# A change to a kernel

A Trainium2 kernel in Tile. Each change is traced through the code before it is run; then its result is given, and at the end why.

## The inputs

From the reference program:

~~~python
D_MODEL = 1024
BATCH = 1
SEQ = 256
DEPTH = 2
CTX_LEN = 256
GRID_W = 64
M_WIDTH = D_MODEL // 2
M_HEAD_DIM = 128
M_HEADS = M_WIDTH // M_HEAD_DIM
N_WIDTH = D_MODEL - M_WIDTH
N_HEAD_DIM = 64
N_HEADS = N_WIDTH // N_HEAD_DIM
MIX_WIDTH = M_WIDTH + N_WIDTH
G_COLS = 4 * M_HEADS
Q_COLS = 2 * M_WIDTH + N_WIDTH
KV_COLS = 2 * M_WIDTH + G_COLS + 2 * N_WIDTH
N_IN = Q_COLS + KV_COLS
CONV_WIDTH = 3
CHUNK = 128
WIN_H = 8
WIN_W = 16
ROPE_AXIS_DIM = M_HEAD_DIM // 2
ROPE_BASE = 10000.0
N_EXPERTS = 16
N_GROUPS = 4
EXPERTS_PER_GROUP = N_EXPERTS // N_GROUPS
TOP_K = 2
MOE_D_FF = 512
NORM_EPS = 1e-6
F_BIAS_LO = 3.0
F_BIAS_HI = 6.0
kernel_name = "hybrid_mlstm_natten_grouped_moe_dit"
_drawn_inputs = setup_inputs
def setup_inputs(seed: int = 0) -> dict:
    key = jax.random.key(seed)
    ks = jax.random.split(key, 24)
    f32 = jnp.float32
    def nrm(k, shape, s):
        return jax.random.normal(k, shape, f32) * s
    gate_base = jnp.concatenate([jnp.zeros((M_HEADS,), f32), jnp.linspace(F_BIAS_LO, F_BIAS_HI, M_HEADS),
                                 jnp.zeros((M_HEADS,), f32), jnp.linspace(F_BIAS_LO, F_BIAS_HI, M_HEADS)])
    return {
        "x": nrm(ks[0], (BATCH, SEQ, D_MODEL), 1.0),
        "c": nrm(ks[1], (BATCH, D_MODEL), 1.0),
        "ctx": nrm(ks[2], (BATCH, CTX_LEN, D_MODEL), 1.0),
        "c_ctx": nrm(ks[3], (D_MODEL,), 1.0),
        "ada_w": nrm(ks[4], (DEPTH, D_MODEL, 6 * D_MODEL), 0.5 * D_MODEL ** -0.5),
        "ada_b": nrm(ks[5], (DEPTH, 6 * D_MODEL), 0.02),
        "norm1_w": 1.0 + nrm(ks[6], (DEPTH, D_MODEL), 0.02),
        "w_in": nrm(ks[7], (DEPTH, D_MODEL, N_IN), D_MODEL ** -0.5),
        "conv_w": nrm(ks[8], (DEPTH, CONV_WIDTH, 2 * M_WIDTH), CONV_WIDTH ** -0.5),
        "conv_b": nrm(ks[9], (DEPTH, 2 * M_WIDTH), 0.02),
        "gate_b": gate_base[None, :] + nrm(ks[10], (DEPTH, G_COLS), 0.1),
        "mnorm_w": 1.0 + nrm(ks[11], (DEPTH, M_WIDTH), 0.02),
        "rpb": nrm(ks[12], (DEPTH, N_HEADS, 2 * WIN_H - 1, 2 * WIN_W - 1), 0.1),
        "w_out": nrm(ks[13], (DEPTH, MIX_WIDTH, D_MODEL), MIX_WIDTH ** -0.5),
        "norm2_w": 1.0 + nrm(ks[14], (DEPTH, D_MODEL), 0.02),
        "router_w": nrm(ks[15], (D_MODEL, N_EXPERTS), D_MODEL ** -0.5),
        "router_b": nrm(ks[16], (N_EXPERTS,), 0.01),
        "exp_w1": nrm(ks[17], (DEPTH, N_EXPERTS, D_MODEL, MOE_D_FF), D_MODEL ** -0.5),
        "exp_w3": nrm(ks[18], (DEPTH, N_EXPERTS, D_MODEL, MOE_D_FF), D_MODEL ** -0.5),
        "exp_w2": nrm(ks[19], (DEPTH, N_EXPERTS, MOE_D_FF, D_MODEL), MOE_D_FF ** -0.5),
        "final_norm_w": 1.0 + nrm(ks[20], (D_MODEL,), 0.02),
    }
def setup_inputs(seed=0):
    import zlib
    import numpy as np
    out = dict(_drawn_inputs(seed))
    spreads = {}
    factors = {'norm1_w': 8.0, 'conv_b': 44.52, 'mnorm_w': 5.593, 'rpb': 8.0, 'final_norm_w': 8.817}
    for name, (base, spread) in spreads.items():
        noise = np.random.default_rng([zlib.crc32(name.encode()), seed]).standard_normal(out[name].shape)
        drawn = base * np.exp(spread * noise) if base else spread * noise
        out[name] = jnp.asarray(drawn.astype(out[name].dtype))
    for name, factor in factors.items():
        out[name] = (out[name] * factor).astype(out[name].dtype)
    return out
~~~

## The kernel

This version passes the check below. Parts that the changes do not touch are left out, as marked.

~~~python
import itertools
from contextlib import ExitStack
import numpy as np
import concourse.bass as bass
import concourse.tile as tile
from concourse import mybir
from concourse.bass import ds
F32 = mybir.dt.float32
F32R = mybir.dt.float32r
BF = mybir.dt.bfloat16
I32 = mybir.dt.int32
AF = mybir.ActivationFunctionType
# ... lines 13 to 17 left out
D = 1024
KT = D // P
# ... lines 20 to 24 left out
NE = 16
# ... lines 26 to 31 left out
B = 64
# ... lines 33 to 40 left out
def weave(main, fill, per):
    due = 0.0
    for i, _ in enumerate(main):
        due += per(i) if callable(per) else per
        while due >= 1:
            due -= 1
            if next(fill, None) is None:
# ... lines 48 to 64 left out
class Stream:
# ... lines 66 to 72 left out
    def next(self, ahead=None):
        ahead = self.ahead if ahead is None else ahead
# ... lines 75 to 82 left out
class Kernel:
# ... lines 84 to 88 left out
    def constants(self):
        nc, p, a = self.nc, self.pers, self.a
        cc = self.work.tile([P, 2, KT], F32, name="ccol")
        nc.sync.dma_start(cc, a["c_cols"])
        self.svec = p.tile([P, KT, 62], F32, name="svec")
# ... lines 94 to 97 left out
        self.ident = p.tile([P, P], F32, name="ident")
        nc.vector.tensor_scalar(self.ident, jp, 0.0, None, op0=ALU.is_equal)
# ... lines 100 to 120 left out
        slots = self.work.tile([P, 512], F32, name="slots_f", tag="t2", bufs=T2)[:, :P]
        nc.gpsimd.iota(slots, pattern=[[1, P]], base=0, channel_multiplier=0,
                       allow_small_or_imprecise_dtypes=True)
        self.slots = p.tile([P, P], F32, name="slots")
# ... lines 125 to 131 left out
    def router_constants(self):
        nc, p, a = self.nc, self.pers, self.a
        self.rw = p.tile([P, KT, 32], F32, name="rw")
# ... lines 135 to 147 left out
        t = pool.tile([P, 4, 512], F32, name="raw").rearrange("p a b -> p (a b)")
        (queue or self.nc.sync).dma_start(t, src)
        return t.rearrange("p (k n) -> p k n", n=n)
    def split(self, raw, k, n=2):
        pool = self.hilos[self.nhilo % len(self.hilos)]
        self.nhilo += 1
        hi = pool.tile([P, 2, 512], F32R, name="whi")
        lo = pool.tile([P, 2, 512], F32R, name="wlo")
# ... lines 156 to 158 left out
    def ps(self, dt=F32):
        return self.psum.tile([P, 512], dt, name="ps")
# ... lines 161 to 172 left out
    def ada_chunk(self, acc, raws, i, first, last):
        parts = [raw[:, k] for raw in raws for k in range(raw.shape[1])]
        for k in range(KT):
            q = k % 4
            self.nc.tensor.matmul(acc[q * 32:(q + 1) * 32], self.svec[:, k, 30 - 2 * i:62 - 2 * i], parts[k],
                                  start=first and k < 4, stop=last and k >= 4,
                                  tile_position=(0, 32 * q), skip_group_check=True)
    def ada_norm1(self, l, out, raws):
        nc = self.nc
        n1 = self.work.tile([P, KT], F32, name="n1w")
# ... lines 183 to 186 left out
        S = self.pers.tile([P, KT, 2], F32, name=f"n1S{l}")
        A = self.pers.tile([P, KT, 2], F32, name=f"n1A{l}")
        out[l] = (A, S)
        for half in range(2):
            b = self.ada_bias(l, half, 2, 2) if half else b
            for c0 in (0,) if l or half else (0, 256):
# ... lines 193 to 203 left out
                for j in range(m):
                    nc.tensor.matmul(acc[:, 4 * j:4 * j + 4], part[:, j * P:(j + 1) * P], self.selrow[:, 0:4],
                                     start=True, stop=True, skip_group_check=True)
# ... lines 207 to 209 left out
                nc.vector.scalar_tensor_tensor(A[:, k:k + m], p3[:, :, 1], 1.0, bcast(n1[:, k:k + m, None], [P, m, 2]),
# ... lines 211 to 222 left out
        ps = acc
# ... lines 224 to 228 left out
        ps = self.ps()
# ... lines 230 to 254 left out
    def norm1_T(self, r_, use, rows=None):
# ... lines 256 to 258 left out
        for i in range(2):
            r = rows[i] if rows else self.rstd_row(g0 + i)
# ... lines 261 to 263 left out
        for k in range(0, KT, 2):
            pt = self.ps()
            p3 = pt.rearrange("p (j t) -> p j t", j=2)
            for jj in range(2):
                c = (k + jj) % 4 * P
                for i in range(2):
                    nc.tensor.transpose(p3[:, jj, i * P:(i + 1) * P], xs[i][(k + jj) // 4][:, c:c + P], self.ident)
            use(k, p3)
    def norm1_mod(self, l, k, r_, src):
        nc = self.nc
        A, S = self.ada_out[l]
        s = slice(0, 256) if r_ else slice(256, 512)
        hf = self.work.tile([P, 2, 256], F32, name="hf", tag="t2", bufs=T2)
        for jj in range(2):
            a, b = A[:, k + jj, r_:r_ + 1], S[:, k + jj, r_:r_ + 1]
# ... lines 279 to 285 left out
    def proj_T(self, st, tok, evac):
        nc = self.nc
        acc = None
        for k2 in range(4):
            hi, lo = st.next()
            acc = acc or [self.ps() for _ in range(4)]
            for kk in range(2):
                k = k2 * 2 + kk
                for i in range(4):
# ... lines 295 to 298 left out
                    nc.tensor.matmul(o, lo[:, kk, s], self.hh[:, k, tok], start=False, stop=k == KT - 1)
# ... lines 300 to 302 left out
    def proj_tok(self, st, tiles, evac):
        nc = self.nc
        acc = None
        for k2 in range(4):
            hi, lo = st.next()
            acc = acc or {g: self.ps() for g in tiles}
            for kk in range(2):
                k = k2 * 2 + kk
                for g in tiles:
# ... lines 312 to 314 left out
                    nc.tensor.matmul(acc[g], self.hh[:, k, s], lo[:, kk], start=False, stop=k == KT - 1)
# ... lines 316 to 319 left out
    def proj_gates(self, l, out):
        nc = self.nc
        v8 = lambda t: t.rearrange("p a b -> p (a b)")[:, :KT * P].rearrange("p (k m) -> p k m", k=KT)
        w = v8(self.raw.tile([P, 4, 512], F32, name="raw"))
        nc.sync.dma_start(w, self.a["w_gates"][l])
        yield True
        hi = v8(self.hilo.tile([P, 2, 512], F32R, name="whi"))
        lo = v8(self.hilo.tile([P, 2, 512], F32R, name="wlo"))
        nc.scalar.copy(hi, w)
        nc.vector.tensor_tensor(lo, w, hi.bitcast(F32), op=ALU.subtract)
        ps = self.ps()
        out.append(ps)
        for k in range(KT):
            nc.tensor.matmul(ps, hi[:, k], self.hh[:, k], start=k == 0, stop=False)
            nc.tensor.matmul(ps, hi[:, k], self.hl[:, k], start=False, stop=False)
            nc.tensor.matmul(ps, lo[:, k], self.hh[:, k], start=False, stop=k == KT - 1)
            if k == 3:
                yield True
    def conv(self, l, accs, dst, ctx, k_side):
        nc, w = self.nc, self.work
        g0 = 0 if ctx else 1
        Y = []
        for i, ps in enumerate(accs):
# ... lines 343 to 369 left out
    def gates(self, l, got):
        nc, w, m = self.nc, self.work, self.mix
        ps = got[0]
        gb = w.tile([64, 2], F32, name="gb")
        nc.gpsimd.dma_start(gb, self.a["gate_cols"][l])
        I = w.tile([P, 512], F32, name="gI", tag="t2", bufs=T2)[:64]
# ... lines 376 to 385 left out
        I, Fr = I[:R], Fr[:R]
# ... lines 387 to 403 left out
        mm = m.tile([R, 8], F32, name="gm")
        nc.vector.memset(mm, 0.0)
        for c in range(4):
            s = slice(c * P, (c + 1) * P)
            nc.vector.tensor_tensor_scan(M[:, s], a[:, s], a[:, s], mm[:, c:c + 1], op0=ALU.max, op1=ALU.max)
            e = c * P + P - 1
            nc.vector.tensor_tensor(mm[:, c + 1:c + 2], M[:, e:e + 1], b[:, e:e + 1], op=ALU.add)
# ... lines 411 to 418 left out
        nc.vector.tensor_tensor(wf.rearrange("p (c t) -> p c t", c=4), bcast(mm[:, 0:4, None], [R, 4, P]),
# ... lines 420 to 423 left out
        at = w.tile([P, 512], F32, name="gat", tag="t2", bufs=T2)[:64]
# ... lines 425 to 432 left out
        yield "rows"
        pe = self.ps()
        for g in range(4):
            nc.tensor.matmul(pe[:, g * 64:g * 64 + 64], en[:, g * P:(g + 1) * P], self.ident[:64, :64],
                             start=True, stop=True, skip_group_check=True)
            nc.tensor.matmul(pe[:, 256 + g * 64:320 + g * 64], at[:, g * P:(g + 1) * P], self.ident[:64, :64],
                             start=True, stop=True, skip_group_check=True)
# ... lines 440 to 450 left out
        self.G = NM, WI, enm, wold
    def mlstm_head(self, h, lat_only):
        nc, w = self.nc, self.work
        NM, WI, enm, wold = self.G
        rev = lambda ap: ap.rearrange("p (g t) -> p g t", g=2)[:, :, ::-1]
        tiles = (2, 3) if lat_only else (0, 1, 2, 3)
# ... lines 457 to 459 left out
        for d in range(2):
# ... lines 461 to 470 left out
            wt = w.tile([P, 4, 1], F32, name="wtok", bufs=4)
            e = P - 1 if d == 0 else 0
            nc.vector.tensor_copy(wt, dt[:, :, e:e + 1])
            WT.append(wt)
# ... lines 475 to 483 left out
        for g in range(4):
            s = slice(g * P, (g + 1) * P)
            if g in tiles:
                nc.tensor.matmul(pqk[:, s], self.kT[:, h, s], self.qT[:, h, s], start=True, stop=True,
                                 skip_group_check=True)
            nc.tensor.transpose(pk[:, s], self.kT[:, h, s], self.ident)
# ... lines 490 to 497 left out
        for d in range(2):
            dh = d * 4 + h
            pu = self.ps()
            for c in range(3):
                g = ORDER[d][c]
                nc.tensor.matmul(pu[:, c * 129:c * 129 + 129], KW[d][:, g], self.vt[:, g, h], start=True, stop=True,
                                 skip_group_check=True)
# ... lines 505 to 511 left out
        for d in range(2):
            for half in ((1,) if lat_only else (0, 1)):
                po = self.ps()
                for gi in range(2):
# ... lines 516 to 519 left out
                    nc.tensor.matmul(o, DT[d][:, g], self.vt[:, g, h], start=True, stop=not c, skip_group_check=True)
                    if c:
                        nc.tensor.matmul(o, WB[d][:, s], CS[d][:, c - 1], start=False, stop=True,
                                         skip_group_check=True)
# ... lines 524 to 539 left out
    def attention(self, l, tiles, done):
# ... lines 541 to 543 left out
        def scores(g, i):
# ... lines 545 to 548 left out
            if lat and i % 2 == 0:
                self.B = w.tile([P, 64, 4, 4], F32, name="rpbt", tag="t4", bufs=T4)
                src = self.a["rpb_rows"]
                for r2 in range(2):
                    r = (g - 2) * 2 + r2
                    off = src.offset + ((l * 4 + r) * 2 + i // 2) * 127 * 16
                    with self.tc.issue_after(self.powed.ins):
                        nc.gpsimd.dma_start(self.B[r2 * 64:(r2 + 1) * 64].rearrange("p a b c -> p (a b c)"),
# ... lines 557 to 562 left out
            for j in range(2):
                h, S = 2 * i + j, psS[j]
                if lat:
                    bias = self.mixn.tile([P, 4, 64], F32, name="nbias", bufs=2)
                    nc.gpsimd.tensor_tensor(bias, self.B[:, ::-1, :, h % 4].rearrange("p c r -> p r c"), self.winmask,
# ... lines 568 to 576 left out
        def turn(g, i, ps):
            nk = 4 if g >= 2 else 2
            n = nk * P
            out = []
            for j, p in enumerate(ps):
                pT = self.ps()
                for k in range(nk):
                    nc.tensor.transpose(pT[:, k * P:(k + 1) * P], p[:, k * P:(k + 1) * P], self.ident)
                t = self.att.tile([P, 512], F32, name="prT")
                (nc.vector.tensor_copy if j and i % 2 else nc.scalar.copy)(t[:, :n], pT[:, :n])
                out.append(t)
            return out
        def values(g, i, ts):
# ... lines 590 to 593 left out
            for k in range(nk):
                for j in range(2):
                    h, o = 2 * i + j, slice(64 * j, 64 * j + 64)
                    nc.tensor.matmul(pO[o, i * P:(i + 1) * P], self.nv[:, k, h * 64:(h + 1) * 64],
                                     ts[j][:, k * P:(k + 1) * P], start=k == 0, stop=k == nk - 1,
                                     tile_position=(0, 64 * j), skip_group_check=True)
            if i == 3:
# ... lines 601 to 603 left out
                for h in range(8):
                    o = 64 * (h % 2)
                    nc.tensor.matmul(pR[o:o + 64, h // 2 * P:h // 2 * P + P], bcast(rs[:, h:h + 1], [P, 64]), self.ident,
                                     start=True, stop=True, tile_position=(0, o), skip_group_check=True)
                done(g, pO, pR)
        ps, ts = {}, {}
        for u in range(len(units) + 2):
# ... lines 611 to 614 left out
            if 0 <= u - 1 < len(units):
                ts[u - 1] = turn(*units[u - 1], ps.pop(u - 1))
            yield True
    def transposed(self, src, dst_hi, dst_lo, s, full=None):
        nc = self.nc
        n = src.shape[1] // P
        for kg in range(0, n, 4):
            m = min(4, n - kg)
            pt = self.ps()
            for j in range(m):
                nc.tensor.transpose(pt[:, j * P:(j + 1) * P], src[:, (kg + j) * P:(kg + j + 1) * P], self.ident)
            p3 = pt[:, :m * P].rearrange("p (k t) -> p k t", k=m)
# ... lines 627 to 629 left out
    def mixer(self, l):
        nc, tc, a = self.nc, self.tc, self.a
        last = l == DEPTH - 1
        tiles = (2, 3) if last else (0, 1, 2, 3)
        tok = slice(256, 512) if last else slice(0, 512)
        mp = lambda n, side=None: tc.tile_pool(name=f"{n}{l}", bufs=1, side=side, reuse_waits="tile")
        with mp("mixA") as m:
            hh = m.tile([P, KT, 512], F32R, name="hh")
            hl = m.tile([P, KT, 512], F32R, name="hl")
# ... lines 639 to 649 left out
            with tc.tile_pool(name=f"rawF{l}", bufs=2, reuse_waits="tile") as rawF, \
# ... lines 651 to 653 left out
                with ExitStack() as held:
                    for i in (self.yread, *self.lat_done) if l else ():
                        held.enter_context(tc.issue_after(i.ins))
                    self.mixer_front(l, got, pg, st, tok)
            self.raws, self.hilos = [self.raw], [self.hilo]
            with mp("mixN") as mn:
# ... lines 660 to 696 left out
                def mo():
# ... lines 698 to 704 left out
                    mt.extend((m.tile([P, KT, 512], F32R, name="hh"), m.tile([P, KT, 512], F32R, name="hl")))
# ... lines 706 to 731 left out
    def mixer_front(self, l, got, pg, st, tok):
# ... lines 733 to 752 left out
        if l == 0:
# ... lines 754 to 757 left out
            def mod(*ks):
                for k in ks:
# ... lines 760 to 792 left out
        else:
# ... lines 794 to 798 left out
            with self.tc.issue_after(self.modded.ins):
# ... lines 800 to 805 left out
        rows = False
        for _ in q:
            rows = rows or next(gates) == "rows"
        for i, _ in enumerate(k):
            if i == 0:
                next(convs[0])
            for _ in range(l + 1):
                rows = rows or next(gates) == "rows"
        while not rows:
            rows = next(gates) == "rows"
# ... lines 816 to 828 left out
    def out_proj(self, l, tiles, mh, ml, pool):
        nc, w = self.nc, self.a["w_out"]
        st = Stream(self, [w[l, half, q] for half in range(2) for q in range(2)])
        def mm(acc, g, k2, part):
            hi, lo = part
            s = slice(g * P, (g + 1) * P)
            for kk in range(2):
# ... lines 836 to 838 left out
                nc.tensor.matmul(acc, mh[:, k, s], lo[:, kk], start=False, stop=k == KT - 1)
# ... lines 840 to 856 left out
        for k2 in range(4):
            part = st.next()
            acc = acc or {g: self.ps() for g in tiles}
            for g in tiles:
                mm(acc[g], g, k2, part)
# ... lines 862 to 873 left out
        for n, g in enumerate(tiles):
            acc = self.ps()
            for k2 in range(4):
                mm(acc, g, k2, parts[k2])
# ... lines 878 to 898 left out
        if not l:
            with self.tc.issue_after(self.scored.ins):
                self.route_slots(l, 0)
        if l:
            self.acc = [[self.ps() for _ in range(2)] for _ in tiles]
            with self.tc.issue_after(self.scored.ins):
                for i, t in enumerate(tiles):
                    for h in range(2):
                        nc.tensor.matmul(self.acc[i][h], self.ident, self.X[:, t, h * 512:(h + 1) * 512], start=True,
                                         stop=False, skip_group_check=True)
# ... lines 909 to 926 left out
    def norm2_cols(self, l, tiles):
# ... lines 928 to 941 left out
        self.h2T, self.pl, self.scaled = {}, {}, set()
        n2 = m.tile([P, KT], F32, name="n2w")
# ... lines 944 to 947 left out
        for b in range(4):
            nc.tensor.matmul(cols[:, b * 16:b * 16 + 16], self.mods[:, b * P:(b + 1) * P], self.modselr, start=True,
                             stop=True, skip_group_check=True)
        c3 = cols[:, :64].rearrange("p (b i) -> p b i", b=4)
        A = m.tile([P, KT, 2], F32, name="A2c")
        S = m.tile([P, KT, 2], F32, name="S2c")
        for half in range(2):
# ... lines 955 to 957 left out
            nc.vector.scalar_tensor_tensor(A[:, k], c3[:, :, 8 + i:10 + i], 1.0, bcast(n2[:, k, None], [P, 4, 2]),
                                           op0=ALU.add, op1=ALU.mult)
        self.rwA = {}
        for r in kinds:
            self.rwA[r] = m.tile([P, KT, 32], F32, name=f"rwA{r}")
            nc.vector.tensor_tensor(self.rwA[r], self.rw, bcast(A[:, :, r:r + 1], [P, KT, 32]), op=ALU.mult)
        for k in range(KT):
            q = k % 4
            nc.tensor.matmul(cols[32 * q:32 * q + 32, 64:66], self.rw[:, k], S[:, k], start=k < 4, stop=k >= 4,
                             tile_position=(0, 32 * q), skip_group_check=True)
        part = m.tile([P, 2], F32, name="rwS")
        nc.vector.tensor_copy(part, cols[:, 64:66])
        for r in range(2):
            nc.tensor.matmul(cols[:, 128 + r * NE:128 + (r + 1) * NE], bcast(part[:, r:r + 1], [P, P]),
                             self.selrow[:, :NE], start=True, stop=True, skip_group_check=True)
# ... lines 973 to 981 left out
    def norm2_turn(self, g, kg):
        nc = self.nc
        pt = self.ps()
        for j in range(4):
            k = kg * 4 + j
            nc.tensor.transpose(pt[:, j * P:(j + 1) * P], self.X[:, g, k * P:(k + 1) * P], self.ident)
        hT = self.work.tile([P, 4, P], F32, name="h2T", tag="t2", bufs=T2)
        self.turned = (nc.scalar.copy if kg else nc.vector.tensor_copy)(hT, pt.rearrange("p (k t) -> p k t", k=4))
        self.h2T[g, kg] = hT
    def norm2_logits(self, l, g, kg):
        nc, w = self.nc, self.work
        r, i = int(g < 2), g - 2 if l else g
        if kg == 0:
            self.pl[g] = self.ps()
        pl = self.pl[g]
        for q in range(4):
            nc.tensor.matmul(pl[32 * q:32 * q + 32, :P], self.rwA[r][:, kg * 4 + q], self.h2T[g, kg][:, q], start=kg == 0,
                             stop=kg == 1, tile_position=(0, 32 * q), skip_group_check=True)
# ... lines 1000 to 1004 left out
        nc.vector.tensor_copy(part, pl[:, :P])
        self.scored = nc.tensor.matmul(pl[:, P:P + NE], part, self.selrow[:, :NE], start=True, stop=True,
                                       skip_group_check=True)
        nc.vector.scalar_tensor_tensor(self.logits[:, i], pl[:, P:P + NE], self.r2[:, g:g + 1], self.rbS[:, r],
# ... lines 1009 to 1031 left out
    def norm2_parts(self, g):
        with self.tc.issue_after(self.chosen.ins) if g == 3 else ExitStack():
# ... lines 1034 to 1049 left out
    def load_rows(self, u):
# ... lines 1051 to 1055 left out
        rows = []
        for i, n in enumerate(("whi", "wlo")):
            t = pool.tile([P, 2, 512], F32, name=n)
            self.nc.sync.dma_start(t.rearrange("p k n -> p (k n)"), u[:, i * 1024:(i + 1) * 1024])
            rows += [t[:, 0], t[:, 1]]
        return rows
    def prefetch(self, n, queue=None):
        while len(self.loaded) < n:
            u = next(self.units, None)
            if u is None:
                break
            self.loaded.append(self.load_rows(u) if self.whole else self.load(u, queue))
    def take(self, n):
        self.prefetch(n)
        u, self.loaded = self.loaded[:n], self.loaded[n:]
        return u
    def moe(self, l):
        nc, tc, a = self.nc, self.tc, self.a
        tiles = (2, 3) if l else (0, 1, 2, 3)
        nt = len(tiles)
        with tc.tile_pool(name=f"moe{l}", bufs=1, reuse_waits="tile") as m, \
                tc.tile_pool(name=f"moe2{l}", bufs=2, reuse_waits="tile") as m2, \
                tc.tile_pool(name=f"raw{l}", bufs=RAW2[l], reuse_waits="tile") as raw2, \
                ExitStack() as rest:
# ... lines 1080 to 1084 left out
            else:
                hilo2 = rest.enter_context(tc.tile_pool(name=f"hilo{l}", bufs=HILO2, reuse_waits="tile"))
# ... lines 1087 to 1090 left out
            with tc.issue_after(self.scored.ins):
# ... lines 1092 to 1103 left out
            else:
                self.experts(l, nt, R, self.hd, self.yd, mod5)
                self.raws = [self.raw]
                with tc.issue_after(self.yread.ins):
# ... lines 1108 to 1123 left out
    def route_tiles(self, l, i):
# ... lines 1125 to 1166 left out
        G = nc.gpsimd
        both, wt = t("both", [2, NE]), t("wt", [2])
        with self.tc.issue_after(self.chosen.ins):
            for j in each:
                G.tensor_tensor(both[:, j], O[:, i + j], bcast(sc[:, j, None, :], [P, 2, NE]), op=ALU.mult)
                nc.scalar.activation(R["gw"][:, i + j], both[:, j], AF.Copy, accum_out=wt[:, j, 0:1])
            V.reciprocal(wt[:, :, 1], wt[:, :, 0])
            for j in each:
                nc.scalar.mul(R["gw"][:, i + j], both[:, j], wt[:, j, 1:2])
                if l:
                    G.tensor_tensor(R["gate"][:, i + j], R["gw"][:, i + j, 0], R["gw"][:, i + j, 1], op=ALU.add)
# ... lines 1178 to 1189 left out
            V.tensor_reduce(R["slot"][:, w], both, axis=AX.X, op=ALU.add)
            for j in range(n):
                self.slotted(i + j)
    def earlier(self, i, pp):
        nc, R = self.nc, self.R
        for j in range(i + 1):
            nc.tensor.matmul(pp, self.tri if j == i else self.onesb, R["ind"][:, j], start=j == 0,
                             stop=j == i, skip_group_check=True)
# ... lines 1198 to 1204 left out
    def dispatch(self, tag=""):
# ... lines 1206 to 1209 left out
        for i, c in each:
            self.routed_mm = nc.tensor.matmul(pd[:, 0:2 * NE], R["oh"][:, i, c],
                                              R["val"][:, i, c].rearrange("p f e -> p (f e)"), start=(i, c) == each[0],
                                              stop=(i, c) == each[-1], skip_group_check=True)
# ... lines 1214 to 1220 left out
        for i, c in each:
            nc.tensor.matmul(pw[:, 0:NE], R["oh"][:, i, c].bitcast(F32), R["gw"][:, i, c], start=(i, c) == each[0],
                             stop=(i, c) == each[-1], skip_group_check=True)
# ... lines 1224 to 1243 left out
    def expert_in(self, x, acc):
        nc = self.nc
        acc.extend((self.ps(), self.ps()))
        for h in range(2):
            w13 = self.take(2)
            for q in range(2):
                for i, ps in enumerate(acc):
                    hi, lo = self.split(w13[i], q * 2)
                    for kk in range(2):
# ... lines 1253 to 1256 left out
                        nc.tensor.matmul(ps, xh, lo[:, kk], start=False, stop=k == KT - 1)
# ... lines 1258 to 1270 left out
    def expert_out(self, aT, py, start, stop):
        nc = self.nc
        ah, al = aT
        w2 = self.take(2)
        for half in range(2):
            for k2 in range(2):
                hi, lo = self.split(w2[half], k2 * 2)
                for kk in range(2):
                    k = k2 * 2 + kk
                    nc.tensor.matmul(py[half], ah[:, k], hi[:, kk], start=start and k == 0, stop=False)
                    nc.tensor.matmul(py[half], al[:, k], hi[:, kk], start=False, stop=False)
                    nc.tensor.matmul(py[half], ah[:, k], lo[:, kk], start=False, stop=stop and k == 3)
                self.aside()
    def aside(self):
        if self.side and next(self.side[0], None) is None:
            self.side.pop(0)
    def pipeline(self, x_of, gate_of, done, per, between=None):
# ... lines 1288 to 1294 left out
        for e in range(NE):
            if e + 1 < NE:
                begin(e + 1)
            aT = self.expert_act(accs[e], gate_of(e), 1 if e + 1 < NE else 2)
            if between and e + 1 == NE:
                between()
            if e % per == 0:
                py = [self.ps(), self.ps()]
            self.expert_out(aT, py, e % per == 0, e % per == per - 1)
            if e + 1 < NE:
                run(gens[e + 1])
            if e % per == per - 1:
                done(e, py)
    def experts(self, l, nt, R, hd, yd, mod5):
# ... lines 1309 to 1312 left out
        for x in XG:
            nc.scalar.mul(x.rearrange("p (k s) -> p k s", k=KT), bcast(self.slots[:, None, :], [P, KT, P]), 0.0)
# ... lines 1315 to 1318 left out
        held = self.routed, self.turned
        self.count()
        with tc.issue_after(self.routed_mm.ins), tc.issue_after(self.routed.ins):
# ... lines 1322 to 1332 left out
        def done(e, py):
            if e == NE - 1:
                return combine(py)
            if e == NE - 2:
                return first(py)
            y = self.work.tile([P, D], F32, name="y", tag="t4", bufs=T4)
            for half in range(2):
                nc.scalar.copy(y[:, half * 512:(half + 1) * 512], py[half])
            sc = self.scatter(yd, idx[:, 1, e:e + 1], ntok, y)
            for o in scats:
                self.tc.declare_no_dep(sc.ins, o.ins, reason="other rows")
            scats.append(sc)
            if e == NE - 3:
                self.prefetch(6)
                with tc.issue_after(sc.ins):
# ... lines 1348 to 1353 left out
        def first(py):
            kept.append(modulated(py, XG[(NE + 1) % 3], XG[NE % 3]))
            for g in (2, 3):
                read(g)
                for s in halves:
                    y = Y[g][:, 0, s]
                    nc.gpsimd.tensor_tensor(y, y, Y[g][:, 1, s], op=ALU.add)
                    nc.vector.tensor_tensor(y, y, self.mb5[0][:, s], op=ALU.mult)
                    nc.vector.tensor_tensor(self.X[:, g, s], self.X[:, g, s], y, op=ALU.add)
            for g in (0, 1):
                read(g)
                for s in halves:
                    y = Y[g][:, 0, s]
                    nc.gpsimd.tensor_tensor(y, y, Y[g][:, 1, s], op=ALU.add)
        def modulated(py, t, y):
            for half, s in enumerate(halves):
                nc.vector.tensor_tensor(t[:, s], py[half], self.mb5[0][:, s], op=ALU.mult)
                nc.scalar.copy(y[:, s], py[half])
            return t, y
        def rows(ps, j, src, g, s):
            nc.tensor.matmul(ps, oht[:, g, j], src[:, s], start=j == 0, stop=j == 1)
            return ps
        def between():
            for g in (2, 3):
                for s in halves:
                    lat[g, s.start] = rows(self.ps(), 0, kept[0][0], g, s)
        def read(g):
            Y[g] = self.rawB.tile([P, 4, 512], F32, name="raw").rearrange("p (c h) n -> p c (h n)", c=2)
            self.yread = nc.sync.dma_start(Y[g], yd.rearrange("(c i p) d -> i p c d", c=2, p=P)[g])
        def combine(py):
            t, y = modulated(py, *(self.work.tile([P, D], F32, name=n, tag="t4", bufs=T4) for n in ("ylat", "y")))
            for g in (2, 3):
                for s in halves:
                    nc.vector.tensor_tensor(self.X[:, g, s], self.X[:, g, s], rows(lat[g, s.start], 1, t, g, s), op=ALU.add)
            self.lat_rows = [self.rstd_row(g) for g in (2, 3)]
            self.lat_done = self.squared, self.summed, self.powed
            with ExitStack() as behind:
                for i in self.lat_done:
                    behind.enter_context(tc.issue_after(i.ins))
                for g in (0, 1):
                    for s in halves:
                        z = Y[g][:, 0, s]
                        ps = rows(rows(self.ps(), 0, kept[0][1], g, s), 1, y, g, s)
                        nc.vector.tensor_tensor(z, z, ps, op=ALU.add)
                        nc.gpsimd.tensor_tensor(z, z, self.mb5[1][:, s], op=ALU.mult)
                        nc.gpsimd.tensor_tensor(self.X[:, g, s], self.X[:, g, s], z, op=ALU.add)
        with tc.issue_after(held[0].ins), tc.issue_after(held[1].ins):
            self.pipeline(x_of, lambda e: d[:, 1, e:e + 1], done, 1, between)
    def experts_blocks(self, l, nt, R, mod5):
        nc, tc, m, m2 = self.nc, self.tc, self.m, self.m2
        V, X = nc.vector, self.X
        halves = [slice(0, 512), slice(512, 1024)]
        G, W, A, Y = {}, {}, {}, {}
        slots1 = m.tile([P, 2, B], F32, name="slots1")
        V.tensor_scalar(slots1, self.slots.rearrange("p (b s) -> p b s", b=2), 1.0, None, op0=ALU.add)
        def gather(ps, n, k, oh, b, es):
            i = 0
            for src in (self.h2h, self.h2l):
                for j in range(nt):
                    nc.tensor.matmul(ps[:, n], src[:, j, k * P:(k + 1) * P],
                                     oh[:, j, b, es].rearrange("p e s -> p (e s)"), start=i == 0,
                                     stop=i == 2 * nt - 1, skip_group_check=True)
                    i += 1
        def group(g):
            oh = m2.tile([P, nt, 2, 4, B], F32R, name="goh")
            og = m2.tile([P, nt, 4, B], F32, name="gog")
            for b in range(2):
                for i in range(nt):
                    V.tensor_tensor(oh[:, i, b], bcast(slots1[:, b, None, :], [P, 4, B]),
                                    bcast(R["sg"][:, i, 4 * g:4 * g + 4, None], [P, 4, B]), op=ALU.is_equal)
            yield True
            xT = m2.tile([P, KT, 4, B], F32, name="xT")
            for k in range(0, KT, 2):
                ps = self.ps()
                for kk in range(2):
                    gather(ps, slice(kk * 256, kk * 256 + 256), k + kk, oh, 0, slice(0, 4))
                (nc.scalar.copy if k % 4 else V.tensor_copy)(xT[:, k:k + 2],
                                                             ps.rearrange("p (k e s) -> p k e s", k=2, e=4))
                yield True
            for i in range(nt):
                nc.gpsimd.tensor_tensor(og[:, i], oh[:, i, 1].bitcast(F32),
                                        bcast(R["gate"][:, i, 4 * g:4 * g + 4, None], [P, 4, B]), op=ALU.mult)
            two = lambda i, pr: oh[:, i, 0, 2 * pr:2 * pr + 2].rearrange("p e s -> p (e s)").bitcast(F32)
            ps = self.ps()
            for pr in range(2):
                for i in range(nt):
                    nc.tensor.matmul(ps[:, 4 * pr:4 * pr + 4], two(i, pr), R["gate"][:, i, 4 * g:4 * g + 4],
                                     start=i == 0, stop=i == nt - 1, skip_group_check=True)
            gate = m2.tile([P, 2, 4], F32, name="ggate")
            V.tensor_copy(gate, ps[:, 0:8].rearrange("p (r e) -> p r e", r=2))
            ps = self.ps()
            oht = m2.tile([P, 2, nt, P], F32R, name="goht")
            for pr in range(2):
                for i in range(nt):
                    j = pr * nt + i
                    nc.tensor.transpose(ps[:, j * P:(j + 1) * P], two(i, pr), self.ident)
            nc.scalar.copy(oht, ps.rearrange("p (r i t) -> p r i t", r=2, i=nt))
            G[g] = oh, og, xT, oht, gate
# ... lines 1452 to 1462 stand in the diff
            nc.scalar.activation(s[a], ps[b], AF.Silu)
            if gate is None:
                V.tensor_tensor(s[a], ps[a], s[a], op=ALU.mult)
            else:
                V.scalar_tensor_tensor(s[a], ps[a], gate[a], s[a], op0=ALU.mult, op1=ALU.mult)
            return s[a], self.ident[a, a]
        def turn(s, ident):
            pt = self.ps()
            for j in range(4):
                nc.tensor.transpose(pt[:, j * B:(j + 1) * B], s[:, j * P:(j + 1) * P], ident)
            aT = m2.tile([P, 4, B], F32, name="aT")
            nc.scalar.copy(aT, pt[:, :4 * B].rearrange("p (k s) -> p k s", k=4))
            return aT
        def outer(aT, w):
            py = self.ps()
            for k in range(4):
                pair(py, k, aT[:, k], w[4][k], w[5][k], 4)
            return py
        def rows(y, py):
            for c, s in zip((0, B), halves):
                V.tensor_tensor(y[:, s], py[c:c + B], self.mb5[0][c:c + B, s], op=ALU.mult)
        def extra(e):
            g, j = divmod(e, 4)
            oh, og = G[g][:2]
            ps = self.ps()
            for k in range(KT):
                gather(ps, slice(k * B, (k + 1) * B), k, oh, 1, slice(j, j + 1))
            x = self.work.tile([P, KT, B], F32, name="ex", tag="t2", bufs=T2)
            nc.scalar.copy(x, ps.rearrange("p (k s) -> p k s", k=KT))
            ps = self.ps()
            inner(lambda k: x[:, k], W[e], range(KT), ps)
            aT = turn(*act(ps))
            ps = self.ps()
            for i in range(nt):
                nc.tensor.transpose(ps[:B, i * P:(i + 1) * P], og[:, i, j], self.ident)
            oht = self.work.tile([P, 512], F32, name="eoht", tag="t2", bufs=T2)[:B, :nt * P]
            nc.scalar.copy(oht, ps[:B, :nt * P])
            y = self.work.tile([P, D], F32, name="y", tag="t4", bufs=T4)[:B]
            rows(y, outer(aT, W[e]))
            for i in range(nt):
                for h, s in enumerate(halves):
                    nc.tensor.matmul(acc[i][h], oht[:, i * P:(i + 1) * P], y[:, s], start=False, stop=False,
                                     skip_group_check=True)
        def combine(n, last=False):
            oht = G[n // 2][3][:, n % 2]
            for i in range(nt):
                for h, s in enumerate(halves):
                    if last:
                        nc.tensor.matmul(acc[i][h], oht[:, i].bitcast(F32), Y[n][:, s], start=False, stop=True,
                                         skip_group_check=True)
                    else:
                        for part in Y[n]:
                            nc.tensor.matmul(acc[i][h], oht[:, i], part[:, s], start=False, stop=False,
                                             skip_group_check=True)
        def parts(n):
            t = Y[n]
            yh = self.work.tile([P, D], F32R, name="gyh", tag="t4", bufs=T4)
            yl = self.work.tile([P, D], F32R, name="gyl", tag="t4", bufs=T4)
            nc.scalar.copy(yh, t)
            V.tensor_tensor(yl, t, yh.bitcast(F32), op=ALU.subtract)
            Y[n] = yh, yl
        def final(i, x):
            ss = self.work.tile([P, 4], F32, name="n2q", bufs=4)
            o = [self.work.tile([P, 512], F32, name="fin", tag="t2", bufs=T2) for _ in range(2)]
            for h, s in enumerate(halves):
                junk = self.work.tile([P, 512], F32, name="junk2", tag="t2", bufs=T2)
                nc.scalar.activation(junk, x[h], AF.Square, accum_out=ss[:, h:h + 1])
                V.tensor_tensor(o[h], x[h], X[:, 1, s], op=ALU.mult)
            V.tensor_scalar(ss[:, 2:3], ss[:, 0:1], 1.0 / D, EPS, op0=ALU.mult, op1=ALU.add)
            V.scalar_tensor_tensor(ss[:, 2:3], ss[:, 1:2], 1.0 / D, ss[:, 2:3], op0=ALU.mult, op1=ALU.add)
            nc.gpsimd.tensor_tensor(ss[:, 3:4], ss[:, 2:3], self.mhalf[:, 0:1], op=ALU.pow)
            nc.scalar.mul(o[0], o[0], ss[:, 3:4])
            V.tensor_scalar(o[1], o[1], ss[:, 3:4], None, op0=ALU.mult)
# ... lines 1536 to 1548 stand in the diff
        value = lambda e: nc.values_load(R["cnt"][0:1, 1 + e:2 + e], engines=(ET.PE, ET.Activation, ET.DVE), min_val=0,
                                         max_val=nt * P)
        v = value(0)
# ... lines 1552 to 1557 stand in the diff
            if e + 1 < NE:
                v = value(e + 1)
            if e % 4 == 0 and e + 4 < NE:
                self.side.append(group(e // 4 + 1))
# ... lines 1562 to 1571 stand in the diff
            py = outer(aT, W.pop(e))
            rows(Y[n][odd * B:odd * B + B], py)
            if odd and e + 1 < NE:
                parts(n)
            self.prefetch(len(self.raws) - 6)
            self.aside()
            if e + 1 < NE:
                first(e + 1, range(4, KT))
            self.aside()
        combine(n, True)
        for i in range(nt):
            final(i, acc[i])
        for i in range(nt):
            for h, s in enumerate(halves):
                (V.tensor_copy if h else nc.scalar.copy)(X[:, 2 + i, s], acc[i][h])
        v = nc.values_load(R["cnt"][0:1, 0:1], min_val=0, max_val=nt * P)
        with tc.If(v > P):
            self.overflow_rows(l, nt, R)
            for i in range(nt):
                final(i, [X[:, 2 + i, s] for s in halves])
    def add_mod5(self, y, g, half):
        nc = self.nc
        s = slice(half * 512, (half + 1) * 512)
        t = self.work.tile([P, 512], F32, name="y5", tag="t2", bufs=T2)
        nc.vector.tensor_tensor(t, y, self.mb5[int(g < 2)][:, s], op=ALU.mult)
        nc.vector.tensor_tensor(self.X[:, g, s], self.X[:, g, s], t, op=ALU.add)
    def overflow_expert(self, l, e, src, idx, ntok, gate):
        nc, m, m2, a = self.nc, self.m, self.m2, self.a
        xg = self.work.tile([P, D], F32, name="oxg", tag="t4", bufs=T4)
        nc.gpsimd.memset(xg, 0.0)
        self.gather(src, idx, ntok, xg)
        xT = self.work.tile([P, KT, P], F32, name="oxT", tag="t4", bufs=T4)
        for kg in range(2):
            pt = self.ps()
            for j in range(4):
                k = kg * 4 + j
                nc.tensor.transpose(pt[:, j * P:(j + 1) * P], xg[:, k * P:(k + 1) * P], self.ident)
            nc.vector.tensor_copy(xT[:, kg * 4:kg * 4 + 4], pt.rearrange("p (k t) -> p k t", k=4))
        hps = []
        unit = lambda u, k: a["exp_w"][l, ds(e, 1), u, :, k * 512:(k + 1) * 512].rearrange("o p f -> (o p) f")
        for n in range(2):
            ps = self.ps()
            for k in range(KT):
                wt = self.work.tile([P, 512], F32, name="ow", tag="t2", bufs=T2)
                nc.sync.dma_start(wt, unit(2 * (k // 4) + n, k % 4))
                nc.tensor.matmul(ps, xT[:, k], wt, start=k == 0, stop=k == KT - 1)
            hps.append(ps)
        s = self.work.tile([P, FF], F32, name="os", tag="t2", bufs=T2)
        nc.scalar.activation(s, hps[0], AF.Silu)
        nc.vector.scalar_tensor_tensor(s, hps[1], gate, s, op0=ALU.mult, op1=ALU.mult)
        pt = self.ps()
        for j in range(4):
            nc.tensor.transpose(pt[:, j * P:(j + 1) * P], s[:, j * P:(j + 1) * P], self.ident)
        aT = self.work.tile([P, 4, P], F32, name="oaT", tag="t2", bufs=T2)
        nc.vector.tensor_copy(aT, pt.rearrange("p (k t) -> p k t", k=4))
        y = self.work.tile([P, D], F32, name="oy", tag="t4", bufs=T4)
        for half in range(2):
            ps = self.ps()
            for k in range(4):
                wt = self.work.tile([P, 512], F32, name="ow", tag="t2", bufs=T2)
                nc.sync.dma_start(wt, unit(4 + half, k))
                nc.tensor.matmul(ps, aT[:, k], wt, start=k == 0, stop=k == 3)
            nc.scalar.copy(y[:, half * 512:(half + 1) * 512], ps)
        return y
    def overflow(self, l, nt, R, hd, yd):
        nc, tc, m = self.nc, self.tc, self.m
        ntok = nt * P
        v = nc.values_load(R["cnt"][0:1, 0:1], min_val=0, max_val=ntok)
        with tc.If(v > P):
            for rnd in range(1, nt):
                for i in range(nt):
                    self.slotted(i, rnd)
                idx, d = self.dispatch("o")
                f = m.tile([P, NE, 3], F32, name="of")
                nc.vector.tensor_copy(f[:, :, 0:2], idx.rearrange("p f e -> p e f"))
                nc.vector.tensor_copy(f[:, :, 2], d[:, 1])
                tab = self.dram.tile([NE, P, 3], F32, name="otab")
                nc.sync.dma_start(tab.rearrange("e p f -> p e f"), f)
                with tc.For_i(0, NE) as e:
                    c = m.tile([P, 3], F32, name="oc")
# ... lines 1652 to 1665 left out
        slot = m.tile([P, nt, 2], F32, name="g_slot")
# ... lines 1667 to 1713 left out
                tc.tile_pool(name="raw", bufs=RAW) as self.raw, \
                tc.tile_pool(name="hilo", bufs=2) as self.hilo, \
                tc.tile_pool(name="work", bufs=2) as self.work, \
                tc.tile_pool(name="psum", bufs=8, space=PSUM) as self.psum, \
# ... lines 1718 to 1814 left out
~~~

## The check

Each version is built for the chip and then run in the instruction-level simulator with its race detector on. The run must end, and the outputs must be finite and agree with the reference within bounds. A version can fail by a data race, a semaphore race, a deadlock, NaN or inf, wrong values, a read of memory that it has not written, or a refusal by the build. The simulator fills memory that was never written with NaN and refuses most reads of bytes that still belong to an earlier tile. Tile gives a tile its slot at its first write; tiles of one tag take their slots in the order in which the code first writes them, while other ready work may be reordered; a deadlock over slots is found when the kernel is built.

## Change 1, to the kernel above

~~~diff
--- before.py
+++ after.py
@@ -1452,11 +1452,13 @@
             yield True
         def pair(o, k, x, wa, wb, n):
             for c, wt in ((0, wa), (B, wb)):
-                nc.tensor.matmul(o[c:c + B], x, wt, start=k == 0, stop=k == n - 1, tile_position=(0, c),
-                                 skip_group_check=True)
+                mm = nc.tensor.matmul(o[c:c + B], x, wt, start=k == 0, stop=k == n - 1, tile_position=(0, c),
+                                      skip_group_check=True)
+            return mm
         def inner(x, w, ks, ps, odd=0):
             for k in ks:
-                pair(ps, k, x(k), w[2 * (k // 4) + 1 - odd][k % 4], w[2 * (k // 4) + odd][k % 4], KT)
+                mm = pair(ps, k, x(k), w[2 * (k // 4) + 1 - odd][k % 4], w[2 * (k // 4) + odd][k % 4], KT)
+            return mm
         def act(ps, odd=0, gate=None):
             a, b = slice(odd * B, odd * B + B), slice(B - odd * B, 2 * B - odd * B)
             s = self.work.tile([P, 512], F32, name="s1", tag="t2", bufs=T2)
@@ -1536,13 +1538,15 @@
             for h, s in enumerate(halves):
                 nc.sync.dma_start(self.out[i * P:(i + 1) * P, s], o[h])
         def first(e, ks):
-            if e not in A:
-                W[e], A[e] = self.take(6), self.ps()
+            if e not in W:
+                W[e] = self.take(6)
             g, j = divmod(e, 4)
-            inner(lambda k: G[g][2][:, k, j], W[e], ks, A[e], e % 2)
+            return inner(lambda k: G[g][2][:, k, j], W[e], ks, A[e], e % 2)
         acc = self.acc
         self.count()
+        self.pl, self.h2T = {}, {}
         run(group(0))
+        A[0] = self.ps()
         first(0, range(KT))
         mod5()
         nc.gpsimd.dma_start(X[:, 1], self.row_bcast("final_norm_w", 0, D))
@@ -1552,6 +1556,10 @@
         for e in range(NE):
             n, odd = divmod(e, 2)
             turned = act(A.pop(e), odd, G[e // 4][4][:, n % 2, e % 4:e % 4 + 1])
+            if e + 1 < NE:
+                A[e + 1] = self.ps()
+                nc.tensor.matmul(A[e + 1][:, 0:B], self.ident, self.ident[:, 0:B], start=True, stop=True,
+                                 skip_group_check=True)
             with tc.If(v > B):
                 extra(e)
             self.prefetch(len(self.raws) - 2)
@@ -1562,10 +1570,13 @@
             if e + 1 < NE:
                 while (e + 1) // 4 not in G:
                     self.aside()
-                first(e + 1, range(0, 4))
-            aT = turn(*turned)
-            if not odd and e:
-                combine(n - 1)
+                begun = first(e + 1, range(0, 4))
+            with ExitStack() as behind:
+                if e + 1 < NE:
+                    behind.enter_context(tc.issue_after(begun.ins))
+                aT = turn(*turned)
+                if not odd and e:
+                    combine(n - 1)
             self.aside()
             if not odd:
                 Y[n] = self.work.tile([P, D], F32, name="yp", tag="t4", bufs=T4)
~~~

### Trace

1. The hunks in order.
 - `pair` and `inner` now return their last matmul. No buffer changes.
 - `first` tests `if e not in W`, takes only `W[e]`, expects `A[e]` to exist, and returns `inner`'s matmul.
 - After `self.count()`, `self.pl` and `self.h2T` become empty dicts. `A[0] = self.ps()` follows `run(group(0))`.
 - In the loop, after `act(A.pop(e), ...)`, `A[e + 1] = self.ps()` is made and a [128, 64] identity matmul writes it, before `tc.If(v > B)`. The PSUM tag is `ps`, 8 slots of one bank.
 - `begun = first(e + 1, range(0, 4))`. `turn` and `combine(n - 1)` are then traced under `tc.issue_after(begun.ins)`.

2. Return values. `pair` loops over `((0, wa), (B, wb))`, always two trips, so `mm` is bound. `inner` is called with `range(KT)`, `range(0, 4)` or `range(4, KT)`, none empty. `extra` calls `inner(...)` and `outer` calls `pair(...)` and both drop the result. `.ins` on a matmul's return is already used in `tc.issue_after(self.scored.ins)`, where `scored` is a matmul. This closes.

3. Names in `first`. Before the loop, `A[0]` is set and `first(0, range(KT))` takes `W[0]`. At e=0, `A.pop(0)`, then `A[1]` is set, `first(1, range(0, 4))` finds 1 absent from `W` and takes six units, and the later `first(1, range(4, KT))` finds it present. `W.pop(0)` at `outer` does not touch `W[1]`. At e=7 the same holds with 8. At e=14, `A[15]` and `W[15]` are made; at e=15 every use of `A[16]` and `begun` is under `e + 1 < NE`. The old key test was on `A`, the new on `W`, and each expert still takes exactly six units once.

4. Values in the bank. Can the identity numbers survive in `A[e+1]`? The added matmul writes columns 0:64 on all 128 partitions with `start=True, stop=True`. `pair` at k=0 writes `o[0:64]` and `o[64:128]`, 512 columns each, with `start` true. The Trainium skill's PSUM page says such a matmul clears the bits over the whole bank on the quadrants it writes and overwrites: quadrants 0-1 for c=0 and 2-3 for c=64. So all 512 columns are replaced. For k=1..7, start is false and they add. `act` reads both halves after k=7. The identity is erased.

5. Legality of the added matmul. `self.ident` is F32 [P, P] in SBUF, the moving operand is `self.ident[:, 0:B]`, [128, 64], and the output is 64 fp32 columns of one bank. The contraction is 128 on both. `ident` is written in `constants`. This is legal.

6. Order of the added matmul against `pair`. Both are on TensorE, both use all 128 rows, and only column tiles differ, so the different-row-tile hazard does not arise. The TensorE page says matmuls start and complete in program order. Against the bank's former readers on ScalarE or VectorE, the tile's first write is now the added matmul, and it takes the slot's release wait. Later writes follow it on the same queue.

7. Does a PSUM slot run short? `self.acc` holds 4 of 8 banks for tiles (2, 3). At the added matmul, `A[e]` has had its last reader in `act`, the previous `py` its last reader in `rows`. Then `A[e+1]` is the fifth bank, and three remain through the `If`.
 In `extra`: the gather bank is read by a copy; the inner bank by `act`; `pt` by a copy; the transpose bank by a copy; `py` by `rows`. Each is drained before or independently of the next, so three suffice even with overlap. `group` uses one bank at a time, each drained by its copy. `turn` needs one and `outer` one.

8. Suspicion: what if a bank stayed held as long as a Python name kept it? During `extra(1)` that would count acc 4, `A[2]` 1, old `py` 1, the suspended group's `ps` 1, then `extra`'s inner `ps` and `pt`: 9. Is that the rule? Releases are generated per tile from all its accessors, so a finished `py` or group `ps` does not hold a bank. If names did count, the version before, with two banks in `self.pl`, would also exceed 8 at `extra` (4+2+1+1+2), unless unprinted lines 1009 to 1031 drop them. The printed lines therefore favour release after the last access, though clearing `self.pl` suggests that lifetime was on the author's mind. A small doubt remains.

9. Clearing `self.pl` and `self.h2T`. The printed readers are `norm2_logits` and its own entries. `gather` reads `self.h2h` and `self.h2l`, not `h2T`. `norm2_parts`, lines 1034 to 1049, and `overflow_rows` are left out; the former must have filled `h2l` before `group(0)` reads it. No printed later reader uses the cleared dicts.

10. Does `issue_after(begun.ins)` close a cycle? `turn(e)` and `combine(n-1)` on TensorE now come after `begun`, the last matmul for k=3 of e+1. `begun` needs `A[e+1]`, `G[(e+1)//4]`, and units 0 and 1 of `W[e+1]`.
 - `A[e+1]` already owns its bank, from before the `If`.
 - `G` is finished no later than `while (e + 1) // 4 not in G: self.aside()`, traced before `begun` and outside the block.
 - Weights: `self.prefetch(len(self.raws) - 2)` loads ahead with `W[e]` taken. With L pools in rotation, the last prefetched unit is 6(e+1)+L-3, reusing unit 6e+3. Units 6e+4 and 6e+5, which `outer(e)` still needs, are not reused until `self.prefetch(len(self.raws) - 6)` after `outer`. So `begun` does not wait for `turn(e)`.

11. Group buffers of two under the new order. At e=4, `group(2)` is appended and `combine(1)` reads `G[0][3]`, whose `goht` slot group 2 will take. `begun` is `first(5, ...)`, needing `G[1]` only, and 5//4 = 1 is already in `G`, so no aside runs there; the next `self.aside()` follows `combine(1)`. At e=3, group 1 is already in `G` before `first(4)`, and group 1 uses the second set of slots. Group 2 finishes at e=5 with group 0's slots, whose last reader `combine(1)` was at e=4. No cycle forms.

12. Block boundaries. `begun`, `turn` and `combine` lie after this iteration's `If` and before the next, so the edge stays in one block. `extra`'s own `turn` is not under it. The copy in `turn` is on ScalarE and gets no edge; it waits for its transposes as before.

13. Last accumulator order. `combine` still adds with `start=False`, and `combine(n, True)` closes after the loop. Moving it behind `begun` on TensorE changes neither bank nor operand; `A[e+1]` is a different bank, so its `start` does not clear `acc`.

14. The riskiest access is the early write of `A[e + 1]`, closed for values by `start=k == 0` over both partition halves and for space by 4+1 held banks of 8. The new ordering edges lead only forward. The remaining doubt is a slot deadlock from lifetimes that are not printed. The forecast is a pass.

Verdict before the run: it passes the check (chance of passing: 80 in 100).

### Result

The version deadlocked.

~~~text
DeadlockException: Deadlock detected!
Tile raw_9506 (needed by I-9507, InstDMACopy from kernel.py::149) is waiting for a slot of tag 'raw' (without tag= or offset=, a tile's tag is its name) of pool 'rawB1' (bufs=4); all of that tag's slots are held by raw_9283, raw_9285, raw_9287, raw_9289.
Tile raw_9559 (needed by I-9560, InstDMACopy from kernel.py::149) is waiting for a slot of tag 'raw' (without tag= or offset=, a tile's tag is its name) of pool 'raw' (bufs=3); all of that tag's slots are held by raw_9291, raw_9293, raw_9295.
Tile whi_9687 (needed by I-9688, InstDMACopy from kernel.py::1059) is waiting for a slot of tag 'whi' (without tag= or offset=, a tile's tag is its name) of pool 'hilo' (bufs=2); all of that tag's slots are held by whi_9301, whi_9305.
Tile wlo_9689 (needed by I-9690, InstDMACopy from kernel.py::1059) is waiting for a slot of tag 'wlo' (without tag= or offset=, a tile's tag is its name) of pool 'hilo' (bufs=2); all of that tag's slots are held by wlo_9303, wlo_9307.
Tile raw_9683 (needed by I-9684, InstDMACopy from kernel.py::149) is waiting for a slot of tag 'raw' (without tag= or offset=, a tile's tag is its name) of pool 'raw1' (bufs=2); all of that tag's slots are held by raw_9297, raw_9299.
Tile goh_10226 (needed by I-10228, InstTensorTensor from kernel.py::1422) is waiting for a slot of tag 'goh' (without tag= or offset=, a tile's tag is its name) of pool 'moe21' (bufs=2); all of that tag's slots are held by goh_9318, goh_9541.
Tile ps_9423 (needed by I-9422, BassTileConditionalBlock from kernel.py::1563) is waiting for a slot of tag 'ps' (without tag= or offset=, a tile's tag is its name) of pool 'psum' (bufs=8); only 5 of that tag's slots are held (by ps_9211, ps_9212, ps_9213, ps_9214, ps_9420), but this control-flow block can't start until as many are free as its body uses.
If the tiles on a line above must be live at the same time, raise bufs= for their tag or give some of them another tag.
[cut]
~~~

## Trying a fix

The control-flow block of `ps_9423`, `tc.If(v > B)` at line 1563, cannot start: five of eight `ps` banks are held. `ps_9211` to `ps_9214` are the four `self.acc` banks and `ps_9420` is `A[e + 1]`, first written by the added identity matmul. Only three are free. `extra` creates five `ps` tiles (gather, inner, turn, transposes, outer), and the block reserves its use as a whole, so step 7's count of three fails. The passing version held only `acc` there and had four free. The `raw`, `whi`, `wlo` and `goh` waits likely follow from the stalled block; the message is cut. The repair must leave `A[e + 1]` unwritten until the block ends. Moving allocation and matmul directly behind it keeps the early bank, ahead of the group work, and the new ordering.

~~~diff
--- before.py
+++ after.py
@@ -1557,10 +1557,10 @@
             n, odd = divmod(e, 2)
             turned = act(A.pop(e), odd, G[e // 4][4][:, n % 2, e % 4:e % 4 + 1])
+            with tc.If(v > B):
+                extra(e)
             if e + 1 < NE:
                 A[e + 1] = self.ps()
                 nc.tensor.matmul(A[e + 1][:, 0:B], self.ident, self.ident[:, 0:B], start=True, stop=True,
                                  skip_group_check=True)
-            with tc.If(v > B):
-                extra(e)
             self.prefetch(len(self.raws) - 2)
             if e + 1 < NE:
~~~

At each `If`, `A[e]` and the previous `py` have had their last readers, so four `acc` banks are held and four are free, as in the passing version. After the block, `A[e + 1]` is the fifth bank and three serve `group`, `turn` and `outer`, each drained by its copy or `rows`. `start=k == 0` still erases the identity. The remaining risk is a second deadlock from the edge on `begun`, which the first one hid; its operands appear to be free of `turn`. Chance of passing: 86 in 100.

The patched version passed the check.

The run confirms that writing `A[e + 1]` behind the block ends the deadlock and that the edge on `begun` brings no other; the patched version was not run on a chip. The patch cures the fault and gives up the bank claimed, and the matmul issued, before the `If`. "The repair must leave `A[e + 1]` unwritten until the block ends" is too strong: a body of `extra` that needs fewer banks is another place to mend.

## Why change 1 failed

By the message's rule, a block waits for all the slots its body uses. The last readers of `A[e + 1]` stand behind the `If`; the next `act` first writes an `s1` tile of tag `t2`, after the body's `t2` tiles, so the release waits for the block. Before the change the first write stood behind the `If`. Four free banks sufficed and three did not, so the need is four; how the builder counts it is not printed.

On a chip. The build stops while the instructions are being ordered, so no program exists and nothing reaches a chip.

The trace in hindsight. Step 7 went wrong. It listed the five tiles of `extra` and said "Each is drained before or independently of the next, so three suffice even with overlap." That treats the `If` body as ordinary code that takes banks one by one. The printed code gave the figures that should have raised the doubt: five tiles in the body, four banks free before the change and three after. That three are too few is shown by the run, not by these figures alone.

Step 10 counted "`A[e+1]` already owns its bank, from before the `If`" as safety, though holding that bank across the block is the fault. Step 12 looked at block boundaries only for the `issue_after` edge. Step 8 tested a rule about Python names instead of the block's own demand. Step 14 took "4+1 held banks of 8" as proof of enough space; the count holds, but the conclusion falls with step 7. Steps 10 and 11, which found no cycle through the weights or the group buffers, agree with the patched version's pass.

To carry over. When a change moves a tile's first write ahead of a Tile `If` while its last reader stays behind it, count the slots left free and compare them with what the block's body needs before it can start. A body that drains its tiles one after another does not show that fewer slots will do.
